# A change to a kernel

A Trainium2 kernel in Tile for eight cores. Each change is traced through the code before it is run; then its result is given, and at the end why.

## The inputs

From the reference program:

~~~python
D_MODEL = 2048
BATCH = 1
SEQ = 512
DEPTH = 1
PLE_DIM = 256
CHUNK = 128
SGU_GROUPS = 8
SGU_GROUP_DIM = 128
SGU_WIDTH = SGU_GROUPS * SGU_GROUP_DIM
SB_HEADS = 8
SB_HEAD_DIM = 128
SB_WIDTH = SB_HEADS * SB_HEAD_DIM
Q_BLOCK = 128
FFN_HIDDEN = ((8 * D_MODEL + 3 * 256 - 1) // (3 * 256)) * 256
EPS = 1e-6
IN_COLS = 2 * SGU_WIDTH + 3 * SB_WIDTH + 2 * D_MODEL
kernel_name = "hybrid_sgu_stickbreaking_block"
_drawn_inputs = setup_float32
def setup_float32(seed: int = 0) -> dict:
    key = jax.random.key(0)
    ks = jax.random.split(key, 20)
    f = jnp.float32
    def nrm(k, shape, fan_in):
        return jax.random.normal(k, shape, f) * (fan_in ** -0.5)
    def gain(k, shape):
        return 1.0 + 0.05 * jax.random.normal(k, shape, f)
    return {
        "x": jax.random.normal(ks[0], (BATCH, SEQ, D_MODEL), f),
        "p": jax.random.normal(ks[1], (DEPTH, BATCH, SEQ, PLE_DIM), f),
        "attn_norm_g": gain(ks[2], (DEPTH, D_MODEL)),
        "w_in": nrm(ks[3], (DEPTH, D_MODEL, IN_COLS), D_MODEL),
        "sgu_norm_g": gain(ks[4], (DEPTH, SGU_GROUPS, SGU_GROUP_DIM)),
        "w_s": nrm(ks[5], (DEPTH, SGU_GROUPS, CHUNK, CHUNK), CHUNK),
        "b_s": 1.0 + 0.1 * jax.random.normal(ks[6], (DEPTH, SGU_GROUPS, CHUNK), f),
        "q_norm_g": gain(ks[7], (DEPTH, SB_HEAD_DIM)),
        "k_norm_g": gain(ks[8], (DEPTH, SB_HEAD_DIM)),
        "w_up_a": nrm(ks[9], (DEPTH, SGU_WIDTH, D_MODEL), SGU_WIDTH),
        "w_up_b": nrm(ks[10], (DEPTH, SB_WIDTH, D_MODEL), SB_WIDTH),
        "w_o": nrm(ks[11], (DEPTH, D_MODEL, D_MODEL), D_MODEL),
        "ffn_norm_g": gain(ks[12], (DEPTH, D_MODEL)),
        "w_ffn_in": nrm(ks[13], (DEPTH, D_MODEL, 2 * FFN_HIDDEN), D_MODEL),
        "w_ffn_out": nrm(ks[14], (DEPTH, FFN_HIDDEN, D_MODEL), FFN_HIDDEN),
        "ple_norm_g": gain(ks[15], (DEPTH, D_MODEL)),
        "w_ple_gate": nrm(ks[16], (DEPTH, D_MODEL, D_MODEL), D_MODEL),
        "w_ple": nrm(ks[17], (DEPTH, PLE_DIM, D_MODEL), PLE_DIM),
    }
def setup_float32(seed=0):
    import zlib
    import numpy as np
    out = dict(_drawn_inputs(seed))
    spreads = {}
    factors = {'sgu_norm_g': 5.143, 'q_norm_g': 7.316, 'k_norm_g': 7.445, 'ple_norm_g': 22.925}
    for name, (base, spread) in spreads.items():
        noise = np.random.default_rng([zlib.crc32(name.encode()), seed]).standard_normal(out[name].shape)
        drawn = base * np.exp(spread * noise) if base else spread * noise
        out[name] = __import__('jax').numpy.asarray(drawn.astype(out[name].dtype))
    for name, factor in factors.items():
        out[name] = (out[name] * factor).astype(out[name].dtype)
    return out
def setup_inputs():
    return {k: jnp.asarray(v).astype(jnp.bfloat16) for k, v in setup_float32(0).items()}
~~~

## The kernel

This version passes the check below. Parts that the changes do not touch are left out, as marked.

~~~python
from concourse import bass, mybir
import concourse.tile as tile
BF = mybir.dt.bfloat16
F32 = mybir.dt.float32
AF = mybir.ActivationFunctionType
OP = mybir.AluOpType
GROUPS = [list(range(8))]
ALL = ("core_a", "core_b", "hbm")
EPS = 1e-6
D = 2048
KT = 16
FF = 5632
FL = 704
CH = 256
DEPTH = 4
NB = 6
def input_shard_spec():
    return {
        "w_s": (None, ALL, None, None),
        "b_s": (None, ALL, None),
        "sgu_norm_g": (None, ALL, None),
        "w_up_a": (None, None, ALL),
        "w_up_b": (None, None, ALL),
        "w_o": (None, None, ALL),
        "w_ffn_out": (None, ALL, None),
    }
def kernel(tc, ins, outs):
# ... lines 28 to 32 left out
    sp_pid = nc.sync.partition_id()
# ... lines 34 to 36 left out
    with ExitStack() as es:
        cp = es.enter_context(tc.tile_pool(name="cst", bufs=1))
        wp = es.enter_context(tc.tile_pool(name="wts", bufs=1))
        a8 = es.enter_context(tc.tile_pool(name="a8", bufs=4))
        a4 = es.enter_context(tc.tile_pool(name="a4", bufs=10))
        kp = es.enter_context(tc.tile_pool(name="keep", bufs=1))
        sp = es.enter_context(tc.tile_pool(name="work", bufs=2))
        pm = es.enter_context(tc.tile_pool(name="pm", bufs=NB, space=bass.MemoryType.PSUM))
        pt = es.enter_context(tc.tile_pool(name="pt", bufs=2, space=bass.MemoryType.PSUM))
        def big8(name, shape=None, dt=BF):
            return a8.tile(shape or [128, 4128], dt, name=name, tag="a8")
        def big4(name):
            return a4.tile([128, 2048], BF, name=name, tag="a4")
        def bank(name, dt=F32):
            return pm.tile([128, 512 if dt == F32 else 1024], dt, name=name, tag="pm")
        def tbank(name):
            return pt.tile([128, 1024], BF, name=name, tag="pt")
        ident = cp.tile([128, 128], BF, name="ident")
        ident2 = cp.tile([128, 128], BF, name="ident2")
        tri = cp.tile([128, 128], BF, name="tri")
        nones = cp.tile([128, 128], BF, name="nones")
        onec = cp.tile([128, 2], BF, name="onec")
        mask = cp.tile([128, 2, 256], BF, name="mask")
        mhalf = cp.tile([128, 6], F32, name="mhalf")
# ... lines 61 to 69 left out
        wsrc = cp.tile([128, 256], BF, name="wsrc")
        nc.vector.memset(wsrc[:], 0.0)
        nc.vector.memset(onec[:], 1.0)
        nc.gpsimd.memset(mask[:], 1.0)
        nc.gpsimd.affine_select(out=mask[:, 0, :], in_=mask[:, 0, :], compare_op=OP.is_gt, fill=0.0, base=0,
                                pattern=[[1, 256]], channel_multiplier=-1)
        nc.gpsimd.affine_select(out=mask[:, 1, :], in_=mask[:, 1, :], compare_op=OP.is_gt, fill=0.0, base=-128,
                                pattern=[[1, 256]], channel_multiplier=-1)
        gr = cp.tile([64, 128], BF, name="gr")
        grA = cp.tile([16, 128], BF, name="grA")
        nc.vector.memset(gr[:], 0.0)
        nc.scalar.dma_start(out=grA[:], in_=ins["attn_norm_g"][0].rearrange("(k p) -> k p", p=128))
        ws = cp.tile([128, 128], BF, name="ws")
        bB = cp.tile([128, 128], BF, name="bB")
        xt = {}
        loads = []
        ev = {}
        ld = {"t": 1.1, "depth": DEPTH}
        def load(o, i_, nm=None, mb=1.0, half=False):
            b = nc.sync.dma_start(out=o, in_=i_)
            n_ = ld["depth"]
            if len(loads) >= n_:
                tc.add_manual_dep(b.ins, loads[-n_].ins.name,
                                  mybir.DependencyInfo(mybir.DependencyClass.Sync, mybir.DependencyReason.DATA),
                                  reason="bounded loads in flight")
            loads.append(b)
            ld["t"] += mb * (6.2 if half else 3.1)
            if nm:
                ev[nm] = ld["t"] + 1.0
        def load_x(t):
            xt[t] = big4(f"xt{t}")
            load(xt[t][:], x[128 * t:128 * t + 128, :], f"x{t}", 0.5)
        wn = wp.tile([128, KT, 512], BF, name="wn", tag="wA", bufs=1)
        wu = wp.tile([128, KT, 128], BF, name="wu", tag="wu", bufs=1)
        wg = wp.tile([128, KT, 512], BF, name="wg", tag="wB", bufs=1)
# ... lines 105 to 107 left out
        wf = [wp.tile([128, 2, 2 * FL], BF, name=f"wf{i}", tag="wf", bufs=8) for i in range(8)]
        def rows(ap, k0, k1):
            return ap[128 * k0:128 * k1].rearrange("(k p) c -> p k c", p=128)
        wfd = ins["w_ffn_out"][0]
        def load_wg(h):
            for g in range(2):
                load(wg[:, 8 * g:8 * g + 8, 256 * h:256 * h + 256],
                     rows(w_in[:, bass.ds(sp_pid * 256 + 5120 + 2048 * h, 256)], 8 * g, 8 * g + 8), f"wg{h}{g}", 0.5)
        load_x(0)
        load_x(1)
        load_wg(0)
        load_x(2)
        load_x(3)
        for s in range(4):
            for q in range(4):
                load(wn[:, 4 * s:4 * s + 4, 128 * q:128 * q + 128],
                     rows(w_in[:, bass.ds(sp_pid * 128 + 1024 * (q + 1), 128)], 4 * s, 4 * s + 4), f"wn{s}", 0.125, True)
        for h in range(2):
            load(wu[:, 8 * h:8 * h + 8, :], rows(w_in[:, bass.ds(sp_pid * 128, 128)], 8 * h, 8 * h + 8), "wu", 0.25, True)
        load_wg(1)
        def load_small():
            for i, nm in enumerate(("ffn_norm_g", "ple_norm_g")):
                nc.scalar.dma_start(out=gr[16 * i:16 * i + 16, :], in_=ins[nm][0].rearrange("(k p) -> k p", p=128))
            for i, nm in enumerate(("sgu_norm_g", "q_norm_g", "k_norm_g")):
                nc.scalar.dma_start(out=gr[32 + i:33 + i, :], in_=ins[nm][0:1, :] if i else ins[nm][0])
            nc.scalar.dma_start(out=ws[:], in_=ins["w_s"][0, 0])
            nc.scalar.dma_start(out=bB[:], in_=ins["b_s"][0, 0].partition_broadcast(128))
        xo = cp.tile([128, 4, 256], BF, name="xo")
        for i, w_ in enumerate((wua, wub)):
            load(w_[:].rearrange("p (k c) -> p k c", k=8), rows(ins[("w_up_a", "w_up_b")[i]][0], 0, 8), f"wup{i}", 0.5)
        for h in range(2):
            load(wo3[h], rows(ins["w_o"][0], 8 * h, 8 * h + 8), "wo", 0.5)
        load(xo[:], rows(x[:, bass.ds(sp_pid * 256, 256)], 0, 4), "xo", 0.25)
        for i in range(8):
            load(wf[i][:, :, 0:FL], rows(w_ff[:, bass.ds(sp_pid * FL, FL)], 2 * i, 2 * i + 2), None, 0.35)
            load(wf[i][:, :, FL + 64:2 * FL],
                 rows(w_ff[:, bass.ds(sp_pid * FL + FF, 640)], 2 * i, 2 * i + 2), None, 0.32)
            load(wf[i][:, :, FL:FL + 64],
                 rows(w_ff[:, bass.ds(sp_pid * FL + (FF + 640), 64)], 2 * i, 2 * i + 2), f"wf{i}", 0.07)
        nc.scalar.preload_act_table_set("gelu_apprx_tanh_and_others")
        warm = bank("warm")
        def keep_warm(n):
            for _ in range(n):
                nc.tensor.matmul(warm[:, 0:256], nones[:], wsrc[:], start=True, stop=True)
# ... lines 152 to 154 left out
        gA = cp.tile([128, 16], F32, name="gA")
        nc.vector.tensor_copy(gA[:], pg[:, 0:16])
        gT = cp.tile([128, 64], F32, name="gT")
        gF, gP, gS = gT[:, 0:16], gT[:, 16:32], gT[:, 32:33]
        gqk = cp.tile([128, 1], F32, name="gqk")
        gFo = cp.tile([128, 2], F32, name="gFo")
        wsT = cp.tile([128, 128], BF, name="wsT")
        kT = kp.tile([128, 512], BF, name="kT")
        vA = kp.tile([128, 4, 128], BF, name="vA")
        def rsqrt(ss, n, scale, eps, nm):
            ms = sp.tile([128, n], F32, name="ms_" + nm, tag="ms")
            nc.vector.tensor_scalar(ms[:], ss, scale, eps, OP.mult, OP.add)
            r = sp.tile([128, n], F32, name="r_" + nm, tag="rs", bufs=4)
            nc.gpsimd.tensor_tensor(r[:], ms[:], mhalf[:, 0:n], OP.pow)
            return r
        st = {}
        PIECES = (((0, 4), (4, 8)), ((0, 4), (4, 6), (6, 8)))
        clk = [0.0]
# ... lines 173 to 176 left out
        def mm(o, l, r, n, start, stop, **kw):
            nc.tensor.matmul(o, l, r, start=start, stop=stop, **kw)
            clk[0] += n * 0.000512
        def tr(o, i_, idn, cost=0.107):
            nc.tensor.transpose(o, i_, idn)
            clk[0] += cost
        def post(nm, lat=0.0):
            ev[nm] = clk[0] + lat
        def acq(n=1, force=False):
            yield (n, force)
            free[0] -= n
        def rel(n=1):
            free[0] += n
        SETS = {AF.Gelu_apprx_tanh: ("gelu_apprx_tanh_and_others",), AF.Exp: ("natural_log_exp_and_others",),
                AF.Ln: ("natural_log_exp_and_others",), AF.Silu: ("silu_and_others",),
                AF.Tanh: ("gelu_apprx_tanh_and_others", "silu_and_others")}
        def tact(o, i_, f, **kw):
            if act_set[0] not in SETS[f]:
                act_set[0] = SETS[f][-1 if "attn1" in ev else 0]
                nc.scalar.preload_act_table_set(act_set[0])
            nc.scalar.activation(o, i_, f, **kw)
        def unlocked():
            while lock:
                yield lambda: not lock
        def when(c):
            if c is None:
                return 0.0
            if isinstance(c, str):
                return ev.get(c)
            if callable(c):
                return 0.0 if c() else None
            return c
        def run(gens):
            live = [[g, None] for g in gens]
            while live:
# ... lines 212 to 226 left out
                if best is None:
                    assert soon is not None, "nothing can run"
                    if warm_on[0]:
                        keep_warm(int((soon - clk[0] - 0.1) / (0.215 if clk[0] < 10.0 else 0.135)))
                        if soon > 13.0:
                            warm_on[0] = False
                            free[0] += 1
                    clk[0] = soon
                    continue
                try:
# ... lines 237 to 239 left out
        def exchange(dst, src, sem_tag, **pat):
            with tc.collective(replica_groups=GROUPS, shared_outs=[dst], sems=1, stream=sem_tag) as cc:
                inc = cc.remote_dma_broadcast_einops(dst, src, remote_sem=cc.sems[0], **pat)
                cc.wait_inc(cc.sems[0], inc, acquire=[dst])
        def bcast(r, dst, nm, n=2):
            parts = []
            for tt in range(n):
                hi = sp.tile([128, 128], BF, name=f"hi{nm}{tt}", tag="dgh", bufs=4)
                lo = sp.tile([128, 128], BF, name=f"lo{nm}{tt}", tag="dgh", bufs=4)
                nc.vector.tensor_scalar(hi[:], ident[:], r[tt], None, OP.mult)
                nc.vector.scalar_tensor_tensor(lo[:], ident[:], r[tt], hi[:], OP.mult, OP.subtract)
                parts.append((hi, lo))
            yield clk[0] + 1.5
            yield from acq(1, True)
            prb = bank(f"prb{nm}")
            for tt in range(n):
                for i_, q in enumerate(parts[tt]):
                    mm(prb[:, 128 * tt:128 * tt + 128], nones[:], q[:], 128, i_ == 0, i_ == 1)
            nc.vector.tensor_scalar(dst, prb[:, 0:128 * n], -1.0, None, OP.mult)
            rel(1)
        def g_x(t):
            c, tt = t // 2, t % 2
# ... lines 262 to 266 left out
            s1 = sp.tile([128, 1], F32, name=f"s1{t}", tag="s1")
            s2 = sp.tile([128, 2], F32, name=f"s2{t}", tag="s2")
            for h in range(2):
                jk = sp.tile([128, 1024], BF, name=f"jk{t}{h}", tag="f512", bufs=4)
                nc.scalar.activation(jk[:], xx[:, 1024 * h:1024 * h + 1024], AF.Square, accum_out=s2[:, h:h + 1])
            for g in range(2):
                pb = tbank(f"px{t}{g}")
# ... lines 274 to 276 left out
                    tr(p3[:, k, :], xx[:, 128 * kk:128 * kk + 128], ident[:], 0.06)
                nc.vector.tensor_tensor(h3[:, 8 * g:8 * g + 8, 128 * tt:128 * tt + 128], p3,
                                        gA[:, 8 * g:8 * g + 8].unsqueeze(2).to_broadcast([128, 8, 128]), OP.mult)
                yield clk[0] + 0.7
            ev[f"h{t}"] = clk[0] + 1.2
            if t == 1:
                load_small()
            nc.vector.tensor_add(s1[:], s2[:, 0:1], s2[:, 1:2])
            ms = sp.tile([128, 1], F32, name=f"msx{t}", tag="ms")
            nc.vector.tensor_scalar(ms[:], s1[:], 1.0 / D, EPS, OP.mult, OP.add)
            r = kp.tile([128, 1], F32, name=f"rx{t}")
            nc.gpsimd.tensor_tensor(r[:], ms[:], mhalf[:, 0:1], OP.pow)
            st["rx", t] = r
            post(f"rx{t}", 1.6)
        def g_rb(c):
            yield f"rx{2 * c}"
            yield f"rx{2 * c + 1}"
            rB = kp.tile([128, 256], F32, name=f"rBx{c}")
            yield from bcast([st["rx", 2 * c + tt][:, 0:1] for tt in range(2)], rB[:], f"x{c}")
            st["rBx", c] = rB
            post(f"rBx{c}")
        def g_ws():
            yield 21.0
            yield from acq(1)
            pw = bank("pw", BF)
            nc.tensor.transpose(pw[:, 0:128], ws[:], ident[:])
            nc.tensor.transpose(pw[:, 128:192], gr[:], ident[0:64, 0:64])
            nc.vector.tensor_copy(gT[:], pw[:, 128:192])
            nc.vector.scalar_tensor_tensor(gqk[:], gT[:, 33:34], 128.0 ** -0.5, gT[:, 34:35], OP.mult, OP.mult)
            nc.vector.tensor_scalar(gFo[:], gF[:, bass.ds(ve_pid * 2, 2)], 0.5, None, OP.mult)
            nc.vector.tensor_copy(wsT[:], pw[:, 0:128])
            rel(1)
            nc.gpsimd.affine_select(out=wsT[:], in_=wsT[:], compare_op=OP.is_ge, fill=0.0, base=0,
                                    pattern=[[1, 128]], channel_multiplier=-1)
        def g_nat(c):
# ... lines 312 to 314 left out
            if c:
                yield "pz0"
            yield from acq(2)
            h3 = st["h", c]
            pss = [bank(f"pn{2 * c + tt}") for tt in range(2)]
            for s in range(4):
                yield f"wn{s}"
                for tt in range(2):
                    for k in range(4 * s, 4 * s + 4):
                        mm(pss[tt][:], h3[:, k, 128 * tt:128 * tt + 128], wn[:, k, :], 512, k == 0, k == KT - 1)
                    yield None
            post(f"natmm{c}")
            yield f"rx{2 * c + 1}"
            qT = sp.tile([128, 256], BF, name=f"qT{c}", tag="k2", bufs=6)
            st["qT", c] = qT
            vns, qk = [], []
            yield from unlocked()
            s6 = sp.tile([128, 2, 3], F32, name=f"s6{c}", tag="s3")
            vgs = []
            for tt in range(2):
                t = 2 * c + tt
                ps = pss[tt]
                vg = sp.tile([128, 128], F32, name=f"vg{t}", tag="f256", bufs=4)
                jq = sp.tile([128, 128], BF, name=f"jq{t}", tag="jq")
                jv = sp.tile([128, 128], BF, name=f"jv{t}", tag="jv")
                rx = st["rx", t][:, 0:1]
                tact(vg[:], ps[:, 0:128], AF.Gelu_apprx_tanh, scale=rx)
                nc.scalar.activation(jq[:], ps[:, 128:256], AF.Square, scale=rx, accum_out=s6[:, tt, 1:2])
                nc.scalar.activation(jq[:], ps[:, 256:384], AF.Square, scale=rx, accum_out=s6[:, tt, 2:3])
                nc.vector.scalar_tensor_tensor(jv[:], vg[:], 1.0, vg[:], OP.mult, OP.mult, accum_out=s6[:, tt, 0:1])
                nc.scalar.mul(vA[:, t, :], ps[:, 384:512], rx)
                vgs.append(vg)
            r = rsqrt(s6[:].rearrange("p a b -> p (a b)"), 6, 1.0 / 128, EPS, f"n{c}")
            yield clk[0] + 3.0
            for tt in range(2):
                t = 2 * c + tt
                qkn = sp.tile([128, 2, 128], BF, name=f"qkn{t}", tag="qn")
                rq = sp.tile([128, 2], F32, name=f"rq{t}", tag="rq")
                nc.vector.tensor_scalar(rq[:], r[:, 3 * tt + 1:3 * tt + 3], st["rx", t][:, 0:1], None, OP.mult)
                nc.vector.tensor_tensor(qkn[:], pss[tt][:, 128:384].rearrange("p (a b) -> p a b", a=2),
                                        rq[:].unsqueeze(2).to_broadcast([128, 2, 128]), OP.mult)
                qk.append((qkn[:, 0, :], qkn[:, 1, :]))
            for tt in range(2):
                vn = sp.tile([128, 128], BF, name=f"vn{2 * c + tt}", tag="vn")
                nc.vector.tensor_scalar(vn[:], vgs[tt][:], r[:, 3 * tt:3 * tt + 1], None, OP.mult)
                vns.append(vn)
            rel(2)
            st["vn", c] = vns
            post(f"vn{c}", 1.8)
            yield clk[0] + 1.2
            for tt in range(2):
                t = 2 * c + tt
                pb = tbank(f"pq{t}")
                tr(pb[:, 0:128], qk[tt][0], ident[:])
                tr(pb[:, 128:256], qk[tt][1], ident[:])
                nc.vector.tensor_scalar(qT[:, 128 * tt:128 * tt + 128], pb[:, 0:128], gqk[:, 0:1], None, OP.mult)
                nc.scalar.copy(kT[:, 128 * t:128 * t + 128], pb[:, 128:256])
            post(f"qk{c}", 0.7)
        def g_u(c):
            yield f"h{2 * c}"
            yield f"h{2 * c + 1}"
            yield "wu"
            yield from acq(1)
            h3 = st["h", c]
            ps = bank(f"pu{c}")
            for k in range(KT):
                mm(ps[:, 0:256], wu[:, k, :], h3[:, k, :], 256, k == 0, k == KT - 1)
                if k == 7:
                    yield None
            yield f"rBx{c}"
            yield from unlocked()
            uT = sp.tile([128, 256], F32, name=f"uT{c}", tag="f256", bufs=4)
            um = sp.tile([128, 256], F32, name=f"um{c}", tag="f256", bufs=4)
            nc.vector.tensor_tensor(um[:], ps[:, 0:256], st["rBx", c][:], OP.mult)
            tact(uT[:], um[:], AF.Gelu_apprx_tanh)
            yield f"vn{c}"
            ya = sp.tile([128, 256], BF, name=f"ya{c}", tag="k2", bufs=6)
            for tt in range(2):
                sl = slice(128 * tt, 128 * tt + 128)
                sl2 = slice(256 + 128 * tt, 256 + 128 * tt + 128)
                mm(ps[:, sl2], st["vn", c][tt][:], wsT[:], 128, True, True)
                m1 = sp.tile([128, 128], F32, name=f"mx{c}{tt}", tag="dg")
                nc.vector.scalar_tensor_tensor(m1[:], ps[:, sl2], gS, bB[:], OP.mult, OP.add)
                nc.vector.tensor_tensor(ya[:, sl], m1[:], uT[:, sl], OP.mult)
            rel(1)
            yaT = big4(f"yaT{c}")
            st["yaT", c] = yaT
            exchange(yaT[:].rearrange("p (r t) -> p r t", r=8), ya[:], f"a{c}", repeat="R p t -> S p R t")
            post(f"ya{c}", 6.0)
        def g_g(c, i):
            early = i == 0
# ... lines 406 to 409 left out
            if ("tg", c) not in st:
                st["tg", c] = kp.tile([128, 4, 256], BF, name=f"tg{c}", tag="tg", bufs=2)
            tg = st["tg", c]
            h3 = st["h", c]
            yield from acq(1)
            ps = bank(f"pgg{c}{i}")
            p3 = ps[:].rearrange("p (a t) -> p a t", a=2)
            for t0, t1 in (((0, 128), (128, 256)) if early else ((0, 256),)):
                if t0:
                    yield f"h{2 * c + 1}"
                for a in range(2):
# ... lines 421 to 425 left out
                           k == 0, k == KT - 1)
                    yield None
            yield f"rBx{c}"
            yield from unlocked()
            gm = sp.tile([128, 512], F32, name=f"gm{c}{i}", tag="f512", bufs=4)
            g3 = gm[:].rearrange("p (a t) -> p a t", a=2)
            nc.vector.tensor_tensor(g3, p3, st["rBx", c][:].unsqueeze(1).to_broadcast([128, 2, 256]), OP.mult)
            tact(tg[:, 2 * i:2 * i + 2, :], g3, AF.Tanh, scale=0.5)
            rel(1)
            post(f"tg{c}{i}", 1.0)
        def g_attn(c):
            for cc_ in range(c + 1):
                yield f"qk{cc_}"
            yield from acq(c + 3)
            yield from unlocked()
            lock.append(c)
            post(f"pz{c}")
            qT = st["qT", c]
            order = list(reversed(range(c + 1)))
            sps, lbs, pzs, azs = {}, {}, {}, {}
            for p in order:
                pzs[p] = bank(f"pz{c}{p}")
                for j in range(2):
                    kb = 2 * p + j
                    mm(pzs[p][:, 256 * j:256 * j + 256], kT[:, 128 * kb:128 * kb + 128], qT[:], 256, True, True)
            for p in order:
                azs[p] = sp.tile([128, 512], F32, name=f"az{c}{p}", tag="f512", bufs=4)
# ... lines 453 to 456 left out
            for p in order:
                s_ = sp.tile([128, 512], BF, name=f"sp{c}{p}", tag="k1", bufs=8)
# ... lines 459 to 461 left out
                lb = sp.tile([128, 512], F32, name=f"lb{c}{p}", tag="f512", bufs=4)
# ... lines 463 to 469 left out
            for p in order:
# ... lines 471 to 481 left out
                w_ = sp.tile([128, 512], BF, name=f"w{c}{p}", tag="k1", bufs=8)
# ... lines 483 to 496 left out
            yb = sp.tile([128, 256], BF, name=f"yb{c}", tag="k2", bufs=6)
# ... lines 498 to 503 left out
        def g_s3(c):
# ... lines 505 to 507 left out
            mg = sp.tile([128, 512], BF, name=f"mg{c}", tag="k1", bufs=8)
            ms = []
            for i in range(2):
# ... lines 511 to 525 left out
                mi = sp.tile([128, 512], F32, name=f"m{c}{i}", tag="f512", bufs=4)
# ... lines 527 to 540 left out
        def g_s4(c):
# ... lines 542 to 547 left out
            xs = kp.tile([128, 516], BF, name=f"xs{c}")
            sq = sp.tile([128, 512], BF, name=f"sq{c}", tag="k1", bufs=8)
# ... lines 550 to 567 left out
            xr = sp.tile([128, 8, 2, 32], BF, name=f"xr{c}", tag="k1", bufs=8)
# ... lines 569 to 575 left out
            xown = kp.tile([128, 8, 2, 32], BF, name=f"xown{c}")
# ... lines 577 to 580 left out
        def g_s5(c):
# ... lines 582 to 584 left out
            ss = sp.tile([128, 2], F32, name=f"ss{c}", tag="ssx")
            nc.vector.tensor_reduce(ss[:], x3[:, :, 512:516].rearrange("p r (h t) -> p t r h", h=2),
                                    mybir.AxisListType.XY, OP.add)
            r = rsqrt(ss[:], 2, 1.0 / D, EPS, f"f{c}")
            act = kp.tile([128, 6, 256], BF, name=f"act{c}")
            nc.vector.memset(act[64:128, 5, :], 0.0)
            st["act", c] = act
            post(f"rs{c}", 2.5)
            yield "wf7"
            def ff(o, col):
                for k in range(KT):
                    mm(o, wf[k // 2][:, k % 2, col:col + 128],
                       x3[:, k // 2, 256 * (k % 2):256 * (k % 2) + 256], 256, k == 0, k == KT - 1)
            for i in range(6):
                yield from acq(1)
                ps = bank(f"pf{c}{i}")
                tm = sp.tile([128, 512], F32, name=f"tm{c}{i}", tag="f512", bufs=4)
                sg = sp.tile([128, 256], F32, name=f"sg{c}{i}", tag="f256", bufs=4)
                if i < 5:
                    ff(ps[:, 0:256], 128 * i)
                    yield None
                    ff(ps[:, 256:512], 768 + 128 * i)
                else:
                    ff(ps[:, 0:256], 640)
                if i == 0:
                    yield f"rs{c}"
                    rB = sp.tile([128, 256], F32, name=f"rB{c}", tag="rB", bufs=1)
                    yield from bcast([r[:, tt:tt + 1] for tt in range(2)], rB[:], f"f{c}")
                yield from unlocked()
                if i < 5:
                    nc.vector.tensor_tensor(tm[:].rearrange("p (a t) -> p a t", a=2),
                                            ps[:].rearrange("p (a t) -> p a t", a=2),
                                            rB[:].unsqueeze(1).to_broadcast([128, 2, 256]), OP.mult)
                    tact(sg[:], tm[:, 0:256], AF.Silu)
                    nc.vector.tensor_tensor(act[:, i, :], sg[:], tm[:, 256:512], OP.mult)
                else:
                    nc.vector.tensor_tensor(tm[:, 0:256], ps[:, 0:256], rB[:], OP.mult)
                    tact(sg[0:64, :], tm[0:64, 0:256], AF.Silu)
                    nc.vector.tensor_tensor(act[0:64, 5, :], sg[0:64, :], tm[64:128, 0:256], OP.mult)
                rel(1)
                yield None
            post(f"act{c}", 1.6)
            post(f"s5{c}")
        def g_wfo():
            yield "nat1"
            ld["depth"] = 3
            ta = wp.tile([128, 4, D], BF, name="wfo0", tag="wA", bufs=1)
            for i in range(4):
# ... lines 633 to 636 left out
            tb = wp.tile([128, 4, D], BF, name="wfo1", tag="wB", bufs=1)
# ... lines 638 to 694 left out
        def g_gate(part):
            slots = []
            if part == 0:
# ... lines 698 to 701 left out
                slots.append(wp.tile([128, 2048], BF, name="wgt10", tag="wu", bufs=1)[:])
# ... lines 703 to 706 left out
            else:
                yield "s51"
                ld["depth"] = 6
                slots = [wp.tile([128, 2, 2 * FL], BF, name=f"wgt{13 + i}", tag="wf", bufs=8)[:].rearrange(
                    "p a b -> p (a b)")[:, 0:2048] for i in range(3)]
            cols = st.setdefault("wgt", [])
            for sl in slots:
                j, h = len(cols) // 4, len(cols) % 4
                v = sl.rearrange("p (k c) -> p k c", k=4)
                for q in range(2):
                    load(v[:, 2 * q:2 * q + 2, :], rows(ins["w_ple_gate"][0][:, 512 * j:512 * j + 512],
                                                        4 * h + 2 * q, 4 * h + 2 * q + 2))
                cols.append(v)
                yield clk[0] + 1.0
            post(f"gate{part}", 2.0)
        def g_ple():
            yield "px11"
            wpl = []
            for k in range(2):
                t = big4(f"wple{k}")
                for h in range(2):
                    load(t[:, 1024 * h:1024 * h + 1024],
                         ins["w_ple"][0][128 * k:128 * k + 128, 1024 * h:1024 * h + 1024])
                wpl.append(t)
            pns = []
            for c in range(2):
                pn = sp.tile([32, 256], BF, name=f"pn{c}", tag="pn")
                nc.sync.dma_start(out=pn[:], in_=ins["p"][0, 0][bass.ds(sp_pid * 32 + CH * c, 32), :])
                pns.append(pn)
            post("ple_ld")
            yield clk[0] + 12.0
            for c in range(2):
                pn = pns[c]
                pb = tbank(f"pp{c}")
                for k in range(2):
                    tr(pb[:, 32 * k:32 * k + 32], pn[:, 128 * k:128 * k + 128], ident[0:32, 0:32])
                pT = sp.tile([128, 64], BF, name=f"pT{c}", tag="pT")
                nc.scalar.copy(pT[:], pb[:, 0:64])
                yield clk[0] + 1.0
                yield from acq(1)
                ps = bank(f"pple{c}")
                for k in range(2):
                    for j in range(4):
                        mm(ps[32 * j:32 * j + 32, :], pT[:, 32 * k:32 * k + 32],
                           wpl[k][:, 512 * j:512 * j + 512], 128, k == 0, k == 1, tile_position=(0, 32 * j))
                plh = kp.tile([128, 512], F32, name=f"plh{c}", tag="tg", bufs=2)
                nc.scalar.mul(plh[:], ps[:], 0.5)
                rel(1)
                st["plh", c] = plh
        def forms(c, src, b0, b1):
            xg, sq, x2T = st["x7", c]
            n = 2 * (b1 - b0)
            hs = slice(64 * b0, 64 * b1)
            nc.vector.tensor_tensor(xg[:, hs].rearrange("p (k t) -> p k t", k=n),
                                    src.rearrange("p (k t) -> p k t", k=n),
                                    gP[:, 2 * b0:2 * b1].unsqueeze(2).to_broadcast([128, n, 32]), OP.mult)
            nc.scalar.activation(sq[:, hs], src, AF.Square)
            nc.scalar.copy(x2T[:, hs], src)
        def make7(c):
            st["x7", c] = [sp.tile([128, 512], BF, name=f"{nm}{c}", tag="k1", bufs=8) for nm in ("xg", "sq7", "x2T")]
        def g_sum(c):
            for n_, (b0, b1) in enumerate(PIECES[c][:2]):
                yield f"r4{c}{n_}"
                yield ev[f"r4{c}{n_}"] + (0.3 if c else 2.0)
                if n_ == 0:
                    make7(c)
                r4 = st["r4", c]
                w = 64 * (b1 - b0)
                acc = sp.tile([128, 256], F32, name=f"acc{c}{n_}", tag="f256", bufs=4)
                src = r4[:, 512 * b0:512 * b1].rearrange("p (r f) -> p f r", r=8)
                for q in range(0, w, 128):
                    nc.vector.tensor_reduce(acc[:, q:q + 128], src[:, q:q + 128, :], mybir.AxisListType.X, OP.add)
                    if c and q + 128 < w:
                        yield clk[0] + 0.5
                nc.vector.tensor_tensor(acc[:, 0:w], acc[:, 0:w],
                                        st["xown", c][:].rearrange("p r i t -> p (r i t)")[:, 64 * b0:64 * b1], OP.add)
                forms(c, acc[:, 0:w], b0, b1)
                post(f"xg{c}{n_}", 2.2 if c else 4.0)
        def g_s7(c):
            yield f"xg{c}0"
# ... lines 787 to 790 left out
            r6 = [rb[:, 2048 * n:2048 * n + 2048] for n in range(2)]
            yield from acq(3)
            px = pt.tile([128, 512], F32, name=f"px2{c}", tag="pt")
            pgs = [bank(f"pg7{c}{n}") for n in range(2)]
            pn_ = bank(f"pn7{c}")
            def gate(ks, n):
                for k in ks:
                    for j in range(4):
                        mm(pgs[n][32 * j:32 * j + 32, 0:256], xg[:, 32 * k:32 * k + 32],
                           st["wgt"][4 * j + k // 4][:, k % 4, 256 * n:256 * n + 256], 64, k == 0, k == KT - 1,
                           tile_position=(0, 32 * j))
            def squares(ks):
                for k in ks:
                    for j in range(4):
                        mm(px[32 * j:32 * j + 32, 0:1], sq[:, 32 * k:32 * k + 32], onec[:, 0:1], 4,
                           k == 0, k == KT - 1, tile_position=(0, 32 * j))
            def back(ks):
                for k in ks:
                    j, kk = k // 4, k % 4
                    mm(pn_[32 * j:32 * j + 32, 128 * kk:128 * kk + 128], x2T[:, 32 * k:32 * k + 32],
                       ident[:], 32, True, True, tile_position=(0, 32 * j))
# ... lines 812 to 834 left out
            ms = sp.tile([128, 1], F32, name=f"ms7{c}", tag="s1")
            nc.vector.tensor_scalar(ms[:], px[:, 0:1], 4.0 / D, 4.0 * EPS, OP.mult, OP.add)
            rh = sp.tile([128, 1], F32, name=f"rh{c}", tag="rs", bufs=4)
            nc.gpsimd.tensor_tensor(rh[:], ms[:], mhalf[:, 0:1], OP.pow)
            base = sp.tile([128, 512], F32, name=f"base{c}", tag="f512", bufs=4)
            nc.vector.tensor_tensor(base[:], pn_[:], plh[:], OP.add)
            gate(late_k, 0)
            th = sp.tile([128, 512], F32, name=f"th{c}", tag="f512", bufs=4)
            fin = sp.tile([128, 512], BF, name=f"fin{c}", tag="k1", bufs=8)
            late = []
            for n in range(2):
# ... lines 846 to 849 left out
                nc.vector.tensor_tensor(th[:, hs], th[:, hs], plh[:, hs], OP.mult)
                nc.vector.tensor_tensor(fin[:, hs], th[:, hs], base[:, hs], OP.add)
                r3 = r6[n].rearrange("p (r n) -> p r n", r=8)
                exchange(r3, fin[:, hs], f"o{c}{n}", repeat="R p n -> S p R n")
                for j in range(4):
                    late.append((n, out[0, CH * c:CH * c + CH, 512 * j + 256 * n:512 * j + 256 * n + 256].rearrange(
                        "(r t) n -> t r n", t=32), r3[32 * j:32 * j + 32, :, :]))
            rel(3 + c)
            if c == 0:
                post("s70")
                yield "s61"
            for n, o, i_ in late:
                b = (nc.scalar if n and c else nc.sync).dma_start(out=o, in_=i_)
                if c == 0:
                    tc.add_manual_dep(b.ins, st["evac"].ins.name,
                                      mybir.DependencyInfo(mybir.DependencyClass.Sync, mybir.DependencyReason.DATA),
                                      reason="behind the last exchange of partial sums")
        def after(gen, nm, lat=0.0):
            yield from gen
            post(nm, lat)
        from concourse.tile import free_sbuf_bytes_per_partition as fsb
        print("FREE", fsb(tc))
        E_ = mybir.EngineType
        clk[0] = 3.7
        with tc.manual_schedule(engines={E_.PE, E_.Activation, E_.DVE}):
            run([g_x(0), g_x(1), g_x(2), g_x(3), g_rb(0), g_rb(1), g_ws(), g_sum(0), g_sum(1), after(g_nat(0), "nat0"), g_u(0), g_attn(0),
# ... lines 876 to 879 left out
~~~

## The check

Each version is built for the chip and then run in the instruction-level simulator with its race detector on. The run must end, and the outputs must be finite and agree with the reference within bounds. A version can fail by a data race, a semaphore race, a deadlock, NaN or inf, wrong values, a read of memory that it has not written, or a refusal by the build. The simulator fills memory that was never written with NaN and refuses most reads of bytes that still belong to an earlier tile. Tile gives a tile its slot at its first write; tiles of one tag take their slots in the order in which the code first writes them, while other ready work may be reordered; a deadlock over slots is found when the kernel is built. The race detector takes semaphore waits and drains, with what follows from them, as order. Queue order serves between TensorE's matmuls and transposes, except in the row-tile case below; on another engine it does not order a compute instruction's write after an earlier compute instruction's read, whatever the distance. It also counts as data races, when nothing orders them, two engines on one PSUM bank and 32-partition quadrant, reads included; two matmuls from different row tiles of one tiling mode into one bank and quadrant; and two Pool instructions in which different Q7 cores both read or both write the same 16 partitions, the cores being counted from each operand's start partition. A wait on an engine's compute instruction covers its earlier compute instructions. Most reads of SBUF or PSUM bytes last written under another tensor's name are refused, padding included.

## Change 1, to the kernel above

~~~diff
--- before.py
+++ after.py
@@ -84,7 +84,7 @@
         xt = {}
         loads = []
         ev = {}
-        ld = {"t": 1.1, "depth": DEPTH}
+        ld = {"t": 1.2, "depth": DEPTH}
         def load(o, i_, nm=None, mb=1.0, half=False):
             b = nc.sync.dma_start(out=o, in_=i_)
             n_ = ld["depth"]
@@ -115,13 +115,14 @@
                      rows(w_in[:, bass.ds(sp_pid * 256 + 5120 + 2048 * h, 256)], 8 * g, 8 * g + 8), f"wg{h}{g}", 0.5)
         load_x(0)
         load_x(1)
-        load_wg(0)
-        load_x(2)
-        load_x(3)
         for s in range(4):
             for q in range(4):
                 load(wn[:, 4 * s:4 * s + 4, 128 * q:128 * q + 128],
                      rows(w_in[:, bass.ds(sp_pid * 128 + 1024 * (q + 1), 128)], 4 * s, 4 * s + 4), f"wn{s}", 0.125, True)
+            if s == 0:
+                load_wg(0)
+        load_x(2)
+        load_x(3)
         for h in range(2):
             load(wu[:, 8 * h:8 * h + 8, :], rows(w_in[:, bass.ds(sp_pid * 128, 128)], 8 * h, 8 * h + 8), "wu", 0.25, True)
         load_wg(1)
@@ -244,8 +245,8 @@
         def bcast(r, dst, nm, n=2):
             parts = []
             for tt in range(n):
-                hi = sp.tile([128, 128], BF, name=f"hi{nm}{tt}", tag="dgh", bufs=4)
-                lo = sp.tile([128, 128], BF, name=f"lo{nm}{tt}", tag="dgh", bufs=4)
+                hi = sp.tile([128, 128], BF, name=f"hi{nm}{tt}", tag="dgh", bufs=2)
+                lo = sp.tile([128, 128], BF, name=f"lo{nm}{tt}", tag="dgh", bufs=2)
                 nc.vector.tensor_scalar(hi[:], ident[:], r[tt], None, OP.mult)
                 nc.vector.scalar_tensor_tensor(lo[:], ident[:], r[tt], hi[:], OP.mult, OP.subtract)
                 parts.append((hi, lo))
@@ -277,8 +278,8 @@
                     tr(p3[:, k, :], xx[:, 128 * kk:128 * kk + 128], ident[:], 0.06)
                 nc.vector.tensor_tensor(h3[:, 8 * g:8 * g + 8, 128 * tt:128 * tt + 128], p3,
                                         gA[:, 8 * g:8 * g + 8].unsqueeze(2).to_broadcast([128, 8, 128]), OP.mult)
-                yield clk[0] + 0.7
-            ev[f"h{t}"] = clk[0] + 1.2
+                yield clk[0] + 1.0
+            ev[f"h{t}"] = clk[0] + 0.6
             if t == 1:
                 load_small()
             nc.vector.tensor_add(s1[:], s2[:, 0:1], s2[:, 1:2])
@@ -291,7 +292,7 @@
         def g_rb(c):
             yield f"rx{2 * c}"
             yield f"rx{2 * c + 1}"
-            rB = kp.tile([128, 256], F32, name=f"rBx{c}")
+            rB = sp.tile([128, 256], F32, name=f"rBx{c}", tag="rB", bufs=2)
             yield from bcast([st["rx", 2 * c + tt][:, 0:1] for tt in range(2)], rB[:], f"x{c}")
             st["rBx", c] = rB
             post(f"rBx{c}")
@@ -329,39 +330,42 @@
             st["qT", c] = qT
             vns, qk = [], []
             yield from unlocked()
-            s6 = sp.tile([128, 2, 3], F32, name=f"s6{c}", tag="s3")
-            vgs = []
+            sv = sp.tile([128, 2], F32, name=f"sv{c}", tag="s3")
+            vgs, rqs = [], []
             for tt in range(2):
                 t = 2 * c + tt
                 ps = pss[tt]
-                vg = sp.tile([128, 128], F32, name=f"vg{t}", tag="f256", bufs=4)
-                jq = sp.tile([128, 128], BF, name=f"jq{t}", tag="jq")
-                jv = sp.tile([128, 128], BF, name=f"jv{t}", tag="jv")
                 rx = st["rx", t][:, 0:1]
+                sqk = sp.tile([128, 2], F32, name=f"sqk{t}", tag="s3q")
+                jq = sp.tile([128, 2, 128], BF, name=f"jq{t}", tag="jq")
+                vg = sp.tile([128, 128], F32, name=f"vg{t}", tag="f256", bufs=3)
+                for a in range(2):
+                    nc.scalar.activation(jq[:, a, :], ps[:, 128 * a + 128:128 * a + 256], AF.Square, scale=rx,
+                                         accum_out=sqk[:, a:a + 1])
                 tact(vg[:], ps[:, 0:128], AF.Gelu_apprx_tanh, scale=rx)
-                nc.scalar.activation(jq[:], ps[:, 128:256], AF.Square, scale=rx, accum_out=s6[:, tt, 1:2])
-                nc.scalar.activation(jq[:], ps[:, 256:384], AF.Square, scale=rx, accum_out=s6[:, tt, 2:3])
-                nc.vector.scalar_tensor_tensor(jv[:], vg[:], 1.0, vg[:], OP.mult, OP.mult, accum_out=s6[:, tt, 0:1])
-                nc.scalar.mul(vA[:, t, :], ps[:, 384:512], rx)
+                ms = sp.tile([128, 2], F32, name=f"msq{t}", tag="msq")
+                nc.vector.tensor_scalar(ms[:], sqk[:], 1.0 / 128, EPS, OP.mult, OP.add)
+                rq = sp.tile([128, 2], F32, name=f"rq{t}", tag="rq")
+                nc.gpsimd.tensor_tensor(rq[:], ms[:], mhalf[:, 0:2], OP.pow)
+                rqs.append(rq)
                 vgs.append(vg)
-            r = rsqrt(s6[:].rearrange("p a b -> p (a b)"), 6, 1.0 / 128, EPS, f"n{c}")
-            yield clk[0] + 3.0
+            for tt in range(2):
+                t = 2 * c + tt
+                nc.vector.tensor_scalar(vA[:, t, :], pss[tt][:, 384:512], st["rx", t][:, 0:1], None, OP.mult)
             for tt in range(2):
                 t = 2 * c + tt
                 qkn = sp.tile([128, 2, 128], BF, name=f"qkn{t}", tag="qn")
-                rq = sp.tile([128, 2], F32, name=f"rq{t}", tag="rq")
-                nc.vector.tensor_scalar(rq[:], r[:, 3 * tt + 1:3 * tt + 3], st["rx", t][:, 0:1], None, OP.mult)
-                nc.vector.tensor_tensor(qkn[:], pss[tt][:, 128:384].rearrange("p (a b) -> p a b", a=2),
-                                        rq[:].unsqueeze(2).to_broadcast([128, 2, 128]), OP.mult)
+                rx = st["rx", t][:, 0:1]
+                for a in range(2):
+                    nc.vector.tensor_scalar(qkn[:, a, :], pss[tt][:, 128 * a + 128:128 * a + 256], rqs[tt][:, a:a + 1], rx,
+                                            OP.mult, OP.mult)
                 qk.append((qkn[:, 0, :], qkn[:, 1, :]))
+            rel(2)
             for tt in range(2):
-                vn = sp.tile([128, 128], BF, name=f"vn{2 * c + tt}", tag="vn")
-                nc.vector.tensor_scalar(vn[:], vgs[tt][:], r[:, 3 * tt:3 * tt + 1], None, OP.mult)
-                vns.append(vn)
-            rel(2)
-            st["vn", c] = vns
-            post(f"vn{c}", 1.8)
-            yield clk[0] + 1.2
+                jv = sp.tile([128, 128], BF, name=f"jv{2 * c + tt}", tag="jv", bufs=1)
+                nc.vector.scalar_tensor_tensor(jv[:], vgs[tt][:], 1.0, vgs[tt][:], OP.mult, OP.mult,
+                                               accum_out=sv[:, tt:tt + 1])
+            yield clk[0] + 3.0
             for tt in range(2):
                 t = 2 * c + tt
                 pb = tbank(f"pq{t}")
@@ -370,6 +374,14 @@
                 nc.vector.tensor_scalar(qT[:, 128 * tt:128 * tt + 128], pb[:, 0:128], gqk[:, 0:1], None, OP.mult)
                 nc.scalar.copy(kT[:, 128 * t:128 * t + 128], pb[:, 128:256])
             post(f"qk{c}", 0.7)
+            rv = rsqrt(sv[:], 2, 1.0 / 128, EPS, f"n{c}")
+            yield clk[0] + 0.5
+            for tt in range(2):
+                vn = sp.tile([128, 128], BF, name=f"vn{2 * c + tt}", tag="vn")
+                nc.vector.tensor_scalar(vn[:], vgs[tt][:], rv[:, tt:tt + 1], None, OP.mult)
+                vns.append(vn)
+            st["vn", c] = vns
+            post(f"vn{c}", 1.8)
         def g_u(c):
             yield f"h{2 * c}"
             yield f"h{2 * c + 1}"
@@ -382,12 +394,15 @@
                 if k == 7:
                     yield None
             yield f"rBx{c}"
+            uT = sp.tile([128, 256], BF, name=f"uT{c}", tag="uT")
+            um = sp.tile([128, 256], BF, name=f"um{c}", tag="uT")
+            nc.vector.tensor_tensor(um[:], ps[:, 0:256], st["rBx", c][:], OP.mult)
+            rel(1)
             yield from unlocked()
-            uT = sp.tile([128, 256], F32, name=f"uT{c}", tag="f256", bufs=4)
-            um = sp.tile([128, 256], F32, name=f"um{c}", tag="f256", bufs=4)
-            nc.vector.tensor_tensor(um[:], ps[:, 0:256], st["rBx", c][:], OP.mult)
             tact(uT[:], um[:], AF.Gelu_apprx_tanh)
             yield f"vn{c}"
+            yield from acq(1)
+            ps = bank(f"pmx{c}")
             ya = sp.tile([128, 256], BF, name=f"ya{c}", tag="k2", bufs=6)
             for tt in range(2):
                 sl = slice(128 * tt, 128 * tt + 128)
@@ -426,12 +441,12 @@
                            k == 0, k == KT - 1)
                     yield None
             yield f"rBx{c}"
-            yield from unlocked()
-            gm = sp.tile([128, 512], F32, name=f"gm{c}{i}", tag="f512", bufs=4)
+            gm = sp.tile([128, 512], BF, name=f"gm{c}{i}", tag="gm", bufs=3)
             g3 = gm[:].rearrange("p (a t) -> p a t", a=2)
             nc.vector.tensor_tensor(g3, p3, st["rBx", c][:].unsqueeze(1).to_broadcast([128, 2, 256]), OP.mult)
+            rel(1)
+            yield from unlocked()
             tact(tg[:, 2 * i:2 * i + 2, :], g3, AF.Tanh, scale=0.5)
-            rel(1)
             post(f"tg{c}{i}", 1.0)
         def g_attn(c):
             for cc_ in range(c + 1):
@@ -598,8 +613,8 @@
             for i in range(6):
                 yield from acq(1)
                 ps = bank(f"pf{c}{i}")
-                tm = sp.tile([128, 512], F32, name=f"tm{c}{i}", tag="f512", bufs=4)
-                sg = sp.tile([128, 256], F32, name=f"sg{c}{i}", tag="f256", bufs=4)
+                tm = sp.tile([128, 512], BF, name=f"tm{c}{i}", tag="gm", bufs=3)
+                sg = sp.tile([128, 256], F32, name=f"sg{c}{i}", tag="f256", bufs=3)
                 if i < 5:
                     ff(ps[:, 0:256], 128 * i)
                     yield None
@@ -608,20 +623,22 @@
                     ff(ps[:, 0:256], 640)
                 if i == 0:
                     yield f"rs{c}"
-                    rB = sp.tile([128, 256], F32, name=f"rB{c}", tag="rB", bufs=1)
+                    rB = sp.tile([128, 256], F32, name=f"rB{c}", tag="rB", bufs=2)
                     yield from bcast([r[:, tt:tt + 1] for tt in range(2)], rB[:], f"f{c}")
-                yield from unlocked()
                 if i < 5:
                     nc.vector.tensor_tensor(tm[:].rearrange("p (a t) -> p a t", a=2),
                                             ps[:].rearrange("p (a t) -> p a t", a=2),
                                             rB[:].unsqueeze(1).to_broadcast([128, 2, 256]), OP.mult)
+                else:
+                    nc.vector.tensor_tensor(tm[:, 0:256], ps[:, 0:256], rB[:], OP.mult)
+                rel(1)
+                yield from unlocked()
+                if i < 5:
                     tact(sg[:], tm[:, 0:256], AF.Silu)
                     nc.vector.tensor_tensor(act[:, i, :], sg[:], tm[:, 256:512], OP.mult)
                 else:
-                    nc.vector.tensor_tensor(tm[:, 0:256], ps[:, 0:256], rB[:], OP.mult)
                     tact(sg[0:64, :], tm[0:64, 0:256], AF.Silu)
                     nc.vector.tensor_tensor(act[0:64, 5, :], sg[0:64, :], tm[64:128, 0:256], OP.mult)
-                rel(1)
                 yield None
             post(f"act{c}", 1.6)
             post(f"s5{c}")
@@ -730,8 +747,8 @@
                 wpl.append(t)
             pns = []
             for c in range(2):
-                pn = sp.tile([32, 256], BF, name=f"pn{c}", tag="pn")
-                nc.sync.dma_start(out=pn[:], in_=ins["p"][0, 0][bass.ds(sp_pid * 32 + CH * c, 32), :])
+                pn = sp.tile([128, 256], BF, name=f"pnn{c}", tag="k2", bufs=6)[0:32, :]
+                nc.sync.dma_start(out=pn, in_=ins["p"][0, 0][bass.ds(sp_pid * 32 + CH * c, 32), :])
                 pns.append(pn)
             post("ple_ld")
             yield clk[0] + 12.0
@@ -772,7 +789,7 @@
                     make7(c)
                 r4 = st["r4", c]
                 w = 64 * (b1 - b0)
-                acc = sp.tile([128, 256], F32, name=f"acc{c}{n_}", tag="f256", bufs=4)
+                acc = sp.tile([128, 256], F32, name=f"acc{c}{n_}", tag="f256", bufs=3)
                 src = r4[:, 512 * b0:512 * b1].rearrange("p (r f) -> p f r", r=8)
                 for q in range(0, w, 128):
                     nc.vector.tensor_reduce(acc[:, q:q + 128], src[:, q:q + 128, :], mybir.AxisListType.X, OP.add)
@@ -867,8 +884,6 @@
         def after(gen, nm, lat=0.0):
             yield from gen
             post(nm, lat)
-        from concourse.tile import free_sbuf_bytes_per_partition as fsb
-        print("FREE", fsb(tc))
         E_ = mybir.EngineType
         clk[0] = 3.7
         with tc.manual_schedule(engines={E_.PE, E_.Activation, E_.DVE}):
~~~

### Trace

1. Hunks in order.
 - `ld["t"]` becomes 1.2, an estimate only.
 - The load order changes: all `wn`, with `load_wg(0)` after s=0, then `x2`, `x3`, `wu`.
 - `dgh` goes from 4 to 2 slots.
 - `g_x` delays change.
 - `rBx` moves from `kp` to `sp` tag `rB`, 2 slots.
 - `g_nat`: statistics split into `sqk`/`msq`/`rq` per tile and `sv`; `vA` moves to DVE; `vn` moves behind the transposes; `f256` gets 3 slots; `jv` gets 1.
 - `g_u`: `um`/`uT` become BF16 in tag `uT`, and a second bank `pmx` is taken.
 - `g_g`: `gm` is BF16 in tag `gm`, 3 slots, written before the lock.
 - `g_s5`: `tm` shares `gm`, `rB` has 2 slots, and `rel(1)` comes earlier.
 - `g_ple`: `pn` moves to `k2`.
 - `acc` follows `f256` at 3. The FREE print goes.

2. Loads. Estimates: x0 2.75, x1 4.3, wn0 7.4, wg00/01 10.5, wn1 to wn3 19.8, x2 21.35, x3 22.9, wu 26.0, each plus 1.0 in `ev`. The destinations are the same disjoint slices, and each `load` still depends on `loads[-n_]`. `ev` times steer emission order; data waits come from Tile. Could a gate name go missing? All of `x2`, `wg00`, `wn3`, `wu` are still posted. No fault.

3. `dgh` with 2 slots. The DVE order is hi0, lo0, hi1, lo1, then `yield clk[0] + 1.5`, then PE reads hi0, lo0, hi1, lo1. Slots: hi0=0, lo0=1; hi1 needs 0, so DVE waits in its fixed order until PE has done `mm(prb.., hi0)`. Is there a cycle? The matmul on hi0 needs `ident`-derived hi0, `nones` and a bank; it does not need hi1. lo1 waits for the matmul on lo0, and reads hi1, which is held until its own matmul. Within the generator, therefore, no cycle exists.

4. A cycle could come from other generators emitting into the 1.5 µs gap: a DVE instruction after hi1, and a PE instruction before hi0's matmul that needs it, or a bank for `prb` freed by such a DVE instruction. For `rBx0`: `rx1` is posted when `g_x(0)` and `g_x(1)` have emitted all their `h3` writes, so the PE work then open (`wn0`, `wg00`) reads tiles written before hi1. `x2` arrives at about 22, far behind. No cycle there. For `rBx1` and the two `g_s5` broadcasts the gap may hold `g_attn` or `g_s3` work. The printed consumers keep 3.0 between `qkn` and the transposes, and 0.5 plus the 1.8 of `post(f"vn{c}", 1.8)` for `vn`. The bodies of `g_attn`, `g_s3` and `run` are left out, so no printed line forms the cycle. This remains an open risk of D.

5. `rB`, 2 slots, first writes rBx0, rBx1, rBf0, rBf1. rBf0 needs rBx0 free; its readers are `um0` and `gm00`, `gm01`, all of the first chunk, emitted long before `rs0`. rBf1 needs rBx1's readers, which feed `tg1` and `ya1`, upstream of chunk 1's FFN. Both uses now pass the same `bufs=2`. Closed.

6. `g_nat` arithmetic. `sqk[:, a]` sums (rx·ps)² over columns 128..255 and 256..383; `msq` is mean plus EPS; `rq` is its power through `mhalf[:, 0:2]`. `qkn` = ps·rq·rx, two F32 pointer scalars, equal dtype as the VectorE rule in the Trainium skill asks. The old product was the same. `sv[:, tt]` sums vg² and `rsqrt(sv[:], 2, …)` gives `rv[:, tt]`, used in `vn`. `vA` is ps·rx as before. One PSUM input each. Values match.

7. Slots in `g_nat`. `s3q`, `msq`, `rq`, `jq`, `qn` have 2 slots and two tiles per chunk. `rqs` are read by `qkn` before chunk 1. `jv` has one slot: writer and only accessor are DVE instructions in sequence, so Tile can release and reuse it. `f256` with 3: vg0, vg1, then vg2 in the third, vg3 needs vg0, freed by `vn0`. `vn0` is emitted 0.5 after `qk0`, while `g_nat(1)` starts at `pz0` and first issues 32 matmuls of 512 columns, about 8.4 µs. So `vn0` is emitted before the Gelu on Activation that writes vg3. `rel(2)` still follows the last read of `pss`; `jv` reads only `vg`.

8. `vn`, 2 slots: vn2 waits for `mm(.., st["vn", 0][0], wsT)` in `g_u(0)`. The tag and that need existed already; `g_u(0)` now takes `pmx` by a fresh `acq(1)`, after it gave its first bank back. `vn2` comes 8.4 + 3.5 µs or more after `pz0`. Closed unless the left-out scheduler starves `g_u(0)`.

9. Tag `uT`, 2 slots by the pool. Order um0, uT0: `tact(uT, um)` holds both; um0 then frees. um1 takes um0's slot, uT1 waits for uT0, freed by the `ya0` products. Could um1 be emitted before uT0, since um now precedes `unlocked()`? Then um0 and um1 fill both slots, and uT0 has no slot while its own Gelu is what frees um0: a deadlock. It needs `g_u(1)` to finish 16 matmuls (2.1 µs), with `rBx1` ready, while `lock` keeps `g_u(0)` out. `wu` gates both at about 27, and `attn0` starts at about 27 at the earliest, takes 3 banks, and `g_nat(1)` takes 2 more at `pz0`. One bank is left for `g_u(0)`, `g_g` and `prb`. The length of `attn0` and the priorities are left out; possible, not shown.

10. `pmx`: matmuls start=True into columns 256..511 of a new bank, and only those are read. Nothing unwritten is read. `rel(1)` after the `ya` loop matches the new `acq`. `um` in BF16 rounds u by about 0.4 percent before Gelu, of the order of other BF16 steps.

11. `gm`, 3 slots. Written before the lock, freed by Tanh. Users: gm00, gm01, gm10, gm11. gm00 is done early (`wg00` at about 10.5, `rBx0`), before `attn0`; at most three can wait at one lock. `tm` comes later, one per `g_s5` in flight, two in all. `tm` i=5: columns 0..255 written, then only those read; `sg[0:64]` F32 with `tm[64:128]` BF16 starts in different quadrants, a pairing Tile guards by waits.

12. `k2`, 6 slots: qT0, qT1, ya0, ya1, yb0, yb1, then pnn0, pnn1 gated by `px11`, late, when qT0 and ya0 have been read. Only rows 0..31 are written and read; the transposes use `pn[:, …]` of 32 rows. `acc` in 3 `f256` slots: written, then read by `forms`, with a `yield clk[0] + 0.5` between in the first piece of `g_sum(1)`. The FREE print has no effect.

13. Space: the pools sum to 212,736 bytes a partition, which still fits in about 212,800, so no growth decides.

14. Weighing. Arithmetic, banks, dtypes and names hold. The riskiest new accesses are hi1 in the two-slot `dgh` and um1 in the two-slot `uT`; both need an emission order that no printed line gives, and for `dgh` the matmul order hi0 before hi1 closes the direct cycle. The forecast is a pass, with a build-time deadlock as the chief alternative.

Verdict before the run: it passes the check (chance of passing: 56 in 100).

### Result

The version deadlocked.

~~~text
concourse.bass_interp.DeadlockException: Deadlock detected!
Tile mT1_1203 (needed by I-1205, InstRemoteDMABroadcastHostgenTriggerAnt from kernel.py::242) is waiting for a slot of tag 'a8' of pool 'a8' (bufs=4); all of that tag's slots are held by hT0_256, hT1_468, mT0_783, x10_964.
Tile hix11_615 (needed by I-617, InstTensorScalarPtr from kernel.py::250) is waiting for a slot of tag 'dgh' of pool 'work' (bufs=2); all of that tag's slots are held by hix10_611, lox10_612.
Tile wfo0_938 (needed by I-939, InstDMACopy from kernel.py::89) is waiting for a slot of tag 'wA' of pool 'wts' (bufs=1); all of that tag's slots are held by wn_155.
If the tiles on a line above must be live at the same time, raise bufs= for their tag or give some of them another tag.
Core 0, ins I-618, InstTensorScalarPtr from kernel.py::251 deadlocked waiting for instruction I-617, InstTensorScalarPtr from kernel.py::250 to complete in instruction I-618
Core 0, ins I-621, InstTensorTensor from kernel.py::399 deadlocked waiting for instruction I-618, InstTensorScalarPtr from kernel.py::251 to start in instruction I-621
Core 0, ins I-622, InstActivation from kernel.py::198 deadlocked waiting for instruction I-621, InstTensorTensor from kernel.py::399 to complete in instruction I-622
Core 0, ins I-627, InstTensorScalarPtr from kernel.py::412 deadlocked waiting for instruction I-621, InstTensorTensor from kernel.py::399 to start in instruction I-627
Core 0, ins I-628, InstTensorTensor from kernel.py::413 deadlocked waiting for instruction I-627, InstTensorScalarPtr from kernel.py::412 to complete in instruction I-628
Core 0, ins I-628, InstTensorTensor from kernel.py::413 deadlocked waiting for instruction I-622, InstActivation from kernel.py::198 to complete in instruction I-628
Core 0, ins I-629, InstMatmult from kernel.py::179 deadlocked waiting for instruction I-627, InstTensorScalarPtr from kernel.py::412 to complete in instruction I-629
[cut]
~~~

## Trying a fix

Step 4 left this risk open but did not name `g_u(0)`. With `dgh` at `bufs=2`, `hix11` (I-617) waits for the matmuls that read `hix10` and `lox10`. `bcast` emits those only after `yield clk[0] + 1.5`. In that gap `g_u(0)` emits `um` (I-621), Gelu (I-622), the mix read I-627, the product I-628, and matmul I-629. I-629 waits for I-627, likely because both touch bank `pmx0`. DVE order puts I-627 behind I-617, and PE order puts the `prbx1` matmuls behind I-629, which closes the cycle. The tail is cut; the `mT1` and `wfo0` lines look like followers. One repair is to leave no slot wait across the gap. Four slots would do so too, if SBUF is freed for them elsewhere; emitting each pair beside its matmuls keeps two and needs no more SBUF. No second printed cycle shows: `um0` and its Gelu are adjacent.

~~~diff
--- before.py
+++ after.py
@@ -244,5 +244,7 @@
                 cc.wait_inc(cc.sems[0], inc, acquire=[dst])
         def bcast(r, dst, nm, n=2):
-            parts = []
+            yield clk[0] + 1.5
+            yield from acq(1, True)
+            prb = bank(f"prb{nm}")
             for tt in range(n):
                 hi = sp.tile([128, 128], BF, name=f"hi{nm}{tt}", tag="dgh", bufs=2)
@@ -250,10 +252,5 @@
                 nc.vector.tensor_scalar(hi[:], ident[:], r[tt], None, OP.mult)
                 nc.vector.scalar_tensor_tensor(lo[:], ident[:], r[tt], hi[:], OP.mult, OP.subtract)
-                parts.append((hi, lo))
-            yield clk[0] + 1.5
-            yield from acq(1, True)
-            prb = bank(f"prb{nm}")
-            for tt in range(n):
-                for i_, q in enumerate(parts[tt]):
+                for i_, q in enumerate((hi, lo)):
                     mm(prb[:, 128 * tt:128 * tt + 128], nones[:], q[:], 128, i_ == 0, i_ == 1)
             nc.vector.tensor_scalar(dst, prb[:, 0:128 * n], -1.0, None, OP.mult)
~~~

The second pair now waits only for matmuls emitted before it, with no yield between, so neither queue can put foreign work inside that wait. Values, tile count and SBUF stay the same. The emission choices of the other generators should not move. The remaining risks are later slot waits in `gm`, `uT`, `f256` or `k2` that this deadlock hid, and a rounding bound touched by the BF16 `um`, `gm` and `tm`. These weigh less than the closed cycle. Chance of passing: 77 in 100.

The patched version passed the check.

The pass shows that the deadlock is gone once no slot wait of `dgh` spans the pause; such a wait is harmful only where other work closes a cycle around it, as `g_u(0)` did here. The patched version was not run on a chip. It cures the fault and keeps two slots. It gives up building `hi` and `lo` during `yield clk[0] + 1.5`: the second pair still waits for the first pair's matmuls, which are now emitted before it. "No second printed cycle shows" rested on `um0` alone; the pass, not that remark, covers chunk 1. Restoring `bufs=4` was another place, if SBUF is freed for it elsewhere.

## Why change 1 failed

Under `manual_schedule`, PE, Activation and DVE keep the order in which the code emits, and a tile's first write waits for a slot. A slot wait is therefore safe when the instructions that free the slot were emitted before it. Before the change, four slots held all four writes of one broadcast, so none waited for that broadcast's own matmuls. The rule comes from the code and the slot rule.

On a chip. The build stops while the instructions are being ordered, so no program exists and nothing reaches a chip.

The trace in hindsight. Step 4 went wrong. It asked the right question, then wrote "no printed line forms the cycle" and looked for candidates in `g_attn`, `g_s3` and the consumers in `g_nat`, not in `g_u`, whose mix loop is printed: `mm(ps[:, sl2], ...)`, `m1` on DVE, then a second `mm` into the same bank, with no `yield` between.

The timing was on the page too. By step 2, `x3` is ready at 23.9; sixteen transposes at 0.06, two `yield clk[0] + 1.0` and `post(f"rx{t}", 1.6)` put the pause at roughly 28.5 to 30.0. `wu` is ready at 27.0 and its 16 matmuls take 2.1, so `g_u(0)` could reach `um` at about 29.1, inside the pause.

Step 14 repeated the error: hi0's matmul preceding hi1's does not help when other PE work stands before both. The `uT` slots suspected in step 9 are unchanged in the patched version, which passed.

To carry over. When a tag's slots are cut below what a generator writes before a `yield`, list every other generator that can be emitted in that pause, and look for an instruction, queued ahead of the one that frees the slot, that waits for work queued behind the blocked write. Here the first is on PE and the second on DVE; any two engines whose order is fixed can do the same.
